# A change to a kernel

A Trainium2 kernel in raw Bass. Each change is traced through the code before it is run; then its result is given, and at the end why.

## The inputs

From the reference program:

~~~python
D_MODEL = 1024
BATCH = 1
SEQ = 512
DEPTH = 2
N_MIXERS = 2
N_LAYERS_A = (DEPTH + N_MIXERS - 1) // N_MIXERS
N_LAYERS_B = DEPTH // N_MIXERS
LRU_WIDTH = D_MODEL
LRU_HEADS = 4
LRU_HEAD_DIM = LRU_WIDTH // LRU_HEADS
CONV_WIDTH = 4
LRU_C = 8.0
MIN_RAD = 0.9
MAX_RAD = 0.999
POOL_WINDOWS = (2, 4, 8, 16)
POOL_GROUPS = len(POOL_WINDOWS)
POOL_GROUP_DIM = D_MODEL // POOL_GROUPS
D_FF = 4 * D_MODEL
N_MOD = 6
EPS = 1e-6
GRID_W = 64
HEAD_DIM = 64
NA_HEADS = 6
NA_WIN_H = 8
NA_WIN_W = 16
A_WIDTH = NA_HEADS * HEAD_DIM
MLA_HEADS = 6
MLA_Q_RANK = 256
MLA_KV_RANK = 128
MLA_NOPE = 64
MLA_ROPE = 32
MLA_QK = MLA_NOPE + MLA_ROPE
MLA_V = 64
B_WIDTH = MLA_HEADS * MLA_V
ROPE_THETA = 10000.0
Q_BLOCK = 128
CONV_GROUPS = 4
CONV_CH = CONV_GROUPS * HEAD_DIM
CONV_W = 3
C_WIDTH = CONV_CH
D_MIX = A_WIDTH + B_WIDTH + C_WIDTH
IN_SIZES = (A_WIDTH, A_WIDTH, A_WIDTH, MLA_Q_RANK, MLA_KV_RANK, MLA_ROPE, C_WIDTH, C_WIDTH, C_WIDTH)
IN_COLS = sum(IN_SIZES)
N_EXPERTS = 16
def setup_inputs(seed=0):
    out = dict(first_inputs(seed))
    for name, value in second_inputs(seed + 1).items():
        if name != "x":
            out[name + "_2"] = value
    return out
def setup_inputs(seed=0):
    import zlib
    import numpy as np
    out = dict(_drawn_inputs(seed))
    spreads = {}
    factors = {'lru_b_y': 3.88,
     'lru_b_in': 2.736,
     'lru_conv_b': 2.758,
     'lru_b_a': 8.0,
     'lru_b_x': 8.0,
     'lru_b_out': 3.597,
     'q_norm_a_2': 4.64,
     'k_norm_a_2': 5.401,
     'cq_norm_2': 4.184,
     'q_norm_b_2': 4.882,
     'k_norm_b_2': 4.885,
     'b_router_2': 5.633}
    for name, (base, spread) in spreads.items():
        noise = np.random.default_rng([zlib.crc32(name.encode()), seed]).standard_normal(out[name].shape)
        drawn = base * np.exp(spread * noise) if base else spread * noise
        out[name] = jnp.asarray(drawn.astype(out[name].dtype))
    for name, factor in factors.items():
        out[name] = (out[name] * factor).astype(out[name].dtype)
    return out
~~~

## The kernel

This version passes the check below. Parts that the changes do not touch are left out, as marked.

~~~python
from contextlib import ExitStack
import concourse.bass as bass
from concourse import mybir
F32 = mybir.dt.float32
U32 = mybir.dt.uint32
ACT = mybir.ActivationFunctionType
ALU = mybir.AluOpType
AX = mybir.AxisListType
P = 128
D = 1024
S = 512
KC = D // P
TC = S // P
FF = 4096
FC = FF // P
DEPTH = 2
EPS = 1e-6
WINDOWS = (2, 4, 8, 16)
PAD = 16
GRID = 64
NA_HEADS, HD = 6, 64
A_W = NA_HEADS * HD
RPB_H, RPB_W = 15, 31
TOEP = 2 * GRID - 1
B_HEADS, QK, NOPE, ROPE, VD = 6, 96, 64, 32, 64
QR, KVR = 256, 128
CONV = 256
EXPERTS, CAP, EFF = 16, 64, 1024
SLOT = 4096
GELU_C = 0.7978845608028654
VROWS = 35
DVE_LAYER = 173
ROW_A = dict(norm_mix_g=0, norm_ffn_g=16, lru_b_y=32, lru_b_in=40, lru_conv_w=48, lru_conv_b=80,
             lru_b_a=88, lru_b_x=96, lru_lambda=104, lru_b_out=112, pool_scale=120)
B_MOD, B_FINAL, B_C, B_ROWS = 0, 96, 104, 112
G_MIX, G_FFN, G_OUT, G_CQ, G_CKV, G_CONV, G_QA, G_KA = 0, 8, 16, 24, 26, 27, 33, 34
C_ID, C_FLIP, C_MASK, C_COS, C_SIN, C_INV, C_N = 0, 128, 256, 320, 384, 448, 512
class Chain:
    def __init__(self, eng, sem):
        self.eng, self.sem, self.n, self.loops = eng, sem, 0, []
    def value(self):
        v = self.n
        for reg, per in self.loops:
            v = reg * per + v
        return v
    def __call__(self, ins):
        self.n += 1
        ins.then_inc(self.sem, 1)
        self.eng.wait_ge(self.sem, self.value())
    def enter(self, reg, per):
        self.loops.append((reg, per))
        return self.n
    def leave(self, n0, count):
        reg, per = self.loops.pop()
        assert self.n - n0 == per, (self.n - n0, per)
        self.n = n0 + per * count
class Settle:
    def __init__(self, eng, sem):
        self.eng, self.sem = eng, sem
    def __call__(self):
        self.eng.sem_inc(self.sem, 1)
    def wait_ge(self, sem, value):
        self.eng.wait_ge(sem, value)
        if not isinstance(value, int):
            self()
def R1_IN(s, f):
    if s:
        return 16 * (f + 1)
    return 16 * (f + 1) + (112 if f >= 2 else 0) + (48 if f >= 7 else 0)
def one(ap):
    return ap.rearrange("p a n -> p (a n)")
def program(nc, a, out):
    with ExitStack() as ctx:
        def sb(name, shape, dt=F32):
            return ctx.enter_context(nc.sbuf_tensor(name, shape, dt))
        def sem(name):
            return ctx.enter_context(nc.semaphore(name))
        arena = sb("arena", [P, 50176])
        def at(lo, n, pat=None, **kw):
            v = arena[:, lo:lo + n]
            return v.rearrange(pat, **kw) if pat else v
        ps = ctx.enter_context(nc.psum_tensor("ps", [P, 8, 512], F32))
# ... lines 83 to 89 left out
        modc = sb("modc", [P, 96])
# ... lines 91 to 115 left out
        R = 32768
# ... lines 117 to 123 left out
        W = R + 11776
# ... lines 125 to 163 left out
        toep = nc.dram_tensor("toep", (DEPTH, NA_HEADS * RPB_H * TOEP), F32, kind="Internal").ap()
        xn_dram = nc.dram_tensor("xn_rows", (S, D), F32, kind="Internal").ap()
# ... lines 166 to 168 left out
        names = """const_in vecB_in vecA_in vec2_in x_in toep_zero rpb_in toep_out
          vec_T vec_cols xr_T x_done cond_t cond mod_sum mod_ps mod_cols
          sq_done ss_done inv_done rstd_done hn_part h_done
          lam lru_const
# ... lines 173 to 183 left out
        sm = {n: sem(n) for n in names}
# ... lines 185 to 192 left out
        F_FFN = ([3, 3, 3, 2], [8, 7, 7, 6])
        O_FFN = (0, 1)
        R1_FILLS = (12, 11, 11, 10)
        USES = [9, 9, 17, 17, 18, 18]
# ... lines 197 to 205 left out
            def fill(s, dst, src):
                if fills[s] >= 1:
                    sp.wait_ge(r1_used[s], fills[s])
                fills[s] += 1
                sp.dma_start(dst, src).then_inc(r1_in[s], 16)
            def k_rows(w, c0, c1, k0=0, k1=KC):
                return w.rearrange("(k p) n -> p k n", p=P)[:, k0:k1, c0:c1]
            def slot(s, k):
                return ring1[s].rearrange("p (k n) -> p k n", k=k)
# ... lines 215 to 231 left out
            def ffn(l):
                f0, o = F_FFN[l], O_FFN[l]
                settle()
                with sp.Fori(0, 2) as i:
                    for b in range(4):
                        s = (o + b) % 4
                        sp.wait_ge(r1_used[s], i + f0[s])
                        sp.dma_start(slot(s, KC), a["ffn_w1"][l].rearrange("(k p) n -> p k n", p=P)
                                     [:, :, bass.ds(i * 2048 + 512 * b, 512)]).then_inc(r1_in[s], 16)
                settle()
                with sp.Fori(0, 2) as i:
                    for b in range(4):
                        s = (o + b) % 4
                        sp.wait_ge(r1_used[s], i + (f0[s] + 2))
                        sp.dma_start(slot(s, FC), a["ffn_w2"][l].rearrange("(k p) n -> p k n", p=P)
                                     [:, :, bass.ds(i * 512 + P * b, P)]).then_inc(r1_in[s], 16)
# ... lines 248 to 273 left out
                def bias_tiles(h, i):
                    src = toep[bass.ds(l, 1), bass.ds(h * (RPB_H * TOEP), RPB_H * TOEP)]
                    for q in range(2):
                        view = bass.AP(src.tensor, src.offset + (1 - q) * TOEP, [[1, GRID], [1, 13 * TOEP + GRID]])
                        sp.dma_start(bias[i][q * GRID:(q + 1) * GRID].rearrange("p r n -> p (r n)")
                                     [:, 0:13 * TOEP + GRID], view).then_inc(bias_in[i], 16)
# ... lines 280 to 310 left out
                def half(e):
                    return e // 2 if isinstance(e, int) else pair_i
# ... lines 313 to 321 left out
        def _(act):
            settle = Settle(act, sm["settled"])
            def A(out, in_, *args, **kw):
                if settling:
                    settle()
                return nc.scalar.activation(out, in_, *args, **kw)
# ... lines 328 to 342 left out
            def second_vectors(l):
                o = l * VROWS
                for n, r, k in (("norm_mix_2", G_MIX, 8), ("norm_ffn_2", G_FFN, 8), ("out_norm_2", G_OUT, 8),
                                ("cq_norm_2", G_CQ, 2), ("ckv_norm_2", G_CKV, 1)):
                    act.dma_start(vrow[o + r:o + r + k, 2, :],
                                  a[n][l].rearrange("(r p) -> r p", p=P)).then_inc(sm["vec2_in"], 16)
                act.dma_start(vrow[o + G_CONV:o + G_CONV + 6, 2, :],
                              a["conv_w_2"][l].rearrange("w (r p) -> (w r) p", p=P)).then_inc(sm["vec2_in"], 16)
                for n, r in (("q_norm_a_2", G_QA), ("k_norm_a_2", G_KA)):
                    for i in range(2):
                        act.dma_start(vrow[o + r:o + r + 1, 2, HD * i:HD * i + HD],
                                      a[n][l:l + 1, :]).then_inc(sm["vec2_in"], 16)
# ... lines 355 to 362 left out
            def second_tables():
# ... lines 364 to 374 left out
                for l in range(DEPTH):
                    act.dma_start(toep[l].rearrange("(r c) -> r c", c=TOEP), toep_sb[0:90, l, 0:TOEP]).then_inc(sm["toep_out"], 16)
            def norm(u):
                for k in range(KC):
                    act.wait_ge(sm["x_done"], 8 * u + k + 1)
                    A(squares[u][:, k, :], xT[:, k, :], ACT.Square).then_inc(sm["sq_done"], 1)
                act.wait_ge(sm["inv_done"], u + 1)
                A(tmp[1], tmp[0], ACT.Sqrt).then_inc(sm["rstd_done"], 1)
                if u == 4:
                    return
                l, g, sh = u // 2, 5 + u, (0, 3)[u % 2]
                for k in range(KC):
                    act.wait_ge(sm["hn_part"], 8 * u + k + 1)
                    dst = hp[:, k, PAD:] if u == 2 else hT[:, k, :]
                    A(dst, hT[:, k, :], ACT.Identity, scale=small[:, g, k:k + 1],
                      bias=modc[:, l * 48 + sh * 8 + k:l * 48 + sh * 8 + k + 1]).then_inc(sm["h_done"], 1)
            norm(0)
            second_tables()
            settling.append(1)
# ... lines 394 to 405 left out
            def x_in(c, b):
                act.wait_ge(sm["xi_ps"], c + 1)
                A(one(xr[:, bass.ds(c, 1), 3:515]), ps[:, b, :], ACT.Identity,
                  bias=vA[:, bass.ds(c + 40, 1)]).then_inc(sm["xi_sb"], 1)
            def gates(c, j):
                t, n0 = tmp[2 + j], c * 3
                act.wait_ge(sm["gate_ps"], c + 1)
                A(t, ps[:, 2 + 2 * j, :], ACT.Tanh, scale=0.5, bias=small[:, 3, bass.ds(c, 1)]).then_inc(sm["gate_act"], 1)
                act.wait_ge(sm["gate_act"], n0 + 1)
                A(one(xr[:, bass.ds(c, 1), 0:512]), t, ACT.Tanh, scale=small[:, 10, bass.ds(c, 1)],
                  bias=small[:, 10, bass.ds(c, 1)]).then_inc(sm["gate_act"], 1)
                act.wait_ge(sm["gate_free"], c + 1)
                A(tmp[4 + j], ps[:, 3 + 2 * j, :], ACT.Tanh, scale=0.5, bias=small[:, 4, bass.ds(c, 1)]).then_inc(sm["gate_act"], 1)
# ... lines 419 to 435 left out
            def ffn(l):
                with act.Fori(0, 2) as i:
                    for b, j in ((b, j) for b in range(4) for j in range(4)):
                        c = i * 16 + (4 * b + j)
                        act.wait_ge(sm["f1_ps"], c + (l * 32 + 1))
                        if j == 3:
                            act.sem_inc(r1_used[(O_FFN[l] + b) % 4], 1)
                        act.wait_ge(sm["u_free"], c + (l * 32 + 3))
                        A(tmp[2 + j % 2], ps[:, j, :], ACT.Relu).then_inc(sm["relu_done"], 1)
            norm(1)
            ffn(0)
            norm(2)
            norm(3)
            ffn(1)
            norm(4)
            act.wait_ge(sm["toep_out"], 32)
            with act.Fori(0, DEPTH) as l:
# ... lines 453 to 456 left out
                def norm2(w):
                    for t in range(TC):
                        if w == 1:
                            act.wait_ge(sm["x_added"], l * 8 + (2 * t + 2))
                        A(xn[:, t, :], x_tok[:, t, :], ACT.Square, accum_out=st[:, t:t + 1]).then_inc(sm["n_ss"], 1)
                    act.wait_ge(sm["n_inv"], l * 2 + (w + 1))
                    A(st[:, 8:12], st[:, 4:8], ACT.Sqrt).then_inc(sm["n_rstd"], 1)
                    for k in range(KC):
                        act.wait_ge(sm["xt_ps"], l * 16 + (8 * w + k + 1))
                        A(hnT[:, k, :], ps[:, 4 + k % 2, :], ACT.Copy,
                          scale=gain[:, (G_MIX, G_FFN)[w] + k:(G_MIX, G_FFN)[w] + k + 1]).then_inc(sm["hn_ready"], 1)
# ... lines 468 to 473 left out
                def head_root(i):
                    act.wait_ge(sm["qk_ss"], l * 2 + (i + 1))
                    A(st[:, 48:96], st[:, 48:96], ACT.Sqrt).then_inc(sm["qk_r"], 1)
# ... lines 477 to 503 left out
                def stage(kind, p, dp, steps):
                    for i in steps:
                        act.wait_ge(sm["st_T"], l * 18 + p * (2, 4)[kind] + ((0, 6)[kind] + (2, 4)[kind] * dp + i + 1))
                        if kind == 0:
                            for rows, h in ((slice(0, P), 0),) if i == 0 else ((slice(0, HD), 0), (slice(HD, P), 1)):
                                ins = A((qT, kT)[i][rows, h, :], ps[rows, 4 + i, :], ACT.Copy,
                                        scale=gain[rows, G_QA + i:G_QA + i + 1])
                            ins.then_inc(sm["st_copied"], 1)
                        else:
                            A((qT, kT)[i // 2][0:QK, i % 2, :], ps[0:QK, 4 + i % 2, :], ACT.Copy).then_inc(sm["st_copied"], 1)
                    if steps[-1] == (1, 3)[kind]:
                        act.sem_inc(sm["stage_free"], 1)
# ... lines 516 to 534 left out
                    with act.Fori(0, 2) as p:
                        pair(kind, p, (kind, p, 1))
                    pair(kind, 2, (1, 0, 0) if kind == 0 else None)
                act.wait_ge(sm["m_ss"], l + 1)
                A(st[:, 16:24], st[:, 16:24], ACT.Sqrt).then_inc(sm["m_r"], 1)
                for c in range(6):
                    act.wait_ge(sm["mt_ps"], l * 6 + (c + 1))
                    A(hnT[:, c, :], ps[:, 4 + c % 2, :], ACT.Copy, scale=gain[:, G_OUT + c:G_OUT + c + 1]).then_inc(sm["mt_copied"], 1)
                norm2(1)
                act.dma_start(out_t, x_tok).then_inc(sm["acc_saved"], 16)
                act.wait_ge(sm["xn_done"], l * 8 + 8)
                act.dma_start(xn_dram.rearrange("(t p) d -> p t d", p=P), xn).then_inc(sm["xn_saved"], 16)
                act.wait_ge(sm["lg_max"], l + 1)
                A(lg.rearrange("p t e -> p (t e)"), lg.rearrange("p t e -> p (t e)"), ACT.Exp).then_inc(sm["lg_exp"], 1)
                with act.Fori(0, EXPERTS // 2) as i:
                    for b in range(2):
                        n = l * 16 + i * 2 + b
                        act.wait_ge(sm["g_ps"], n + 1)
                        if b == 0:
                            act.sem_inc(r2_used[1], 1)
                        A(hidt[b], ps[:, 2 * b, :], ACT.Tanh, scale=0.5).then_inc(sm["g_tanh"], 1)
                        act.wait_ge(sm["ht_ps"], n + 1)
                        A(hT2[b].rearrange("p k n -> p (k n)"), ps[:, 4, :], ACT.Copy).then_inc(sm["ht_copied"], 1)
                act.wait_ge(sm["put_free"], l * 16 + 18)
                act.dma_start(x_tok, out_t).then_inc(sm["x_ready"], 16)
            act.wait_ge(sm["x_ready"], 48)
        @block.vector
        def _(dve):
            V = nc.vector
            chain = Chain(dve, sm["dve_step"])
            settle = Settle(dve, sm["settled"])
            mul, add, sub = ALU.mult, ALU.add, ALU.subtract
            chain(V.memset(ones[:, :], 1.0))
            V.memset(toep_sb[:, :, :], 0.0).then_inc(sm["toep_zero"], 1)
            dve.wait_ge(sm["vec_T"], 1)
            V.tensor_copy(vB[:, :], ps[:, 5, 0:B_ROWS]).then_inc(sm["vec_cols"], 1)
            for k in range(KC):
                dve.wait_ge(sm["xr_T"], k + 1)
                V.tensor_copy(xT[:, k, :], ps[:, k % 4, :]).then_inc(sm["x_done"], 1)
            dve.wait_ge(sm["vec_cols"], 1)
            dve.wait_ge(sm["cond_t"], 1)
            cond = small[:, 5 + 8, :]
            chain(V.scalar_tensor_tensor(small[:, 14, :], small[:, 0, :], 1.0, vB[:, B_C:B_C + 8], add, mul))
            V.tensor_scalar(cond, small[:, 14, :], 0.5, None, mul).then_inc(sm["cond"], 1)
            dve.wait_ge(sm["cond"], 1)
            dve.wait_ge(sm["vec_T"], 2)
            V.tensor_copy(vA[:, :], ps[:, 4, 0:P]).then_inc(sm["vec_cols"], 1)
            dve.wait_ge(sm["vec_cols"], 2)
            dve.wait_ge(sm["lam"], 2)
            e, z, z2, q = small[:, 2, :], small[:, 11, :], small[:, 12, :], small[:, 14, :]
            chain(V.tensor_scalar(z, e, 2.0, None, add))
            chain(V.reciprocal(z, z))
            chain(V.tensor_tensor(z, z, e, mul))
            chain(V.tensor_tensor(z2, z, z, mul))
            chain(V.tensor_scalar(q, z2, 1.0 / 15, None, mul))
            for n in (13, 11, 9, 7, 5, 3):
                chain(V.scalar_tensor_tensor(q, q, 1.0 / n, z2, add, mul))
            chain(V.scalar_tensor_tensor(q, q, 1.0, z, add, mul))
            chain(V.tensor_scalar(z2, vA[:, 104:112], -1.0, 0.0, mul, ALU.max))
            chain(V.scalar_tensor_tensor(z, q, 2.0, z2, mul, add))
            V.tensor_scalar(small[:, 10, :], z, -2.0, None, mul).then_inc(sm["lru_const"], 1)
            for j in range(2):
                for half in range(2):
                    dve.wait_ge(r1_in[2 * j + half], 16)
                    w = ring1[2 * j + half].rearrange("p (k n) -> p k n", k=4)
                    for kk in range(4):
                        k = 4 * half + kk
                        if k == 0:
                            ins = V.tensor_scalar(acc0[j], w[:, kk, :], cond[:, 0:1], None, mul)
                        else:
                            ins = V.scalar_tensor_tensor(acc0[j], w[:, kk, :], cond[:, k:k + 1], acc0[j], mul, add)
                        if kk == 3:
                            ins.then_inc(r1_used[2 * j + half], 1)
                            dve.wait_ge(r1_used[2 * j + half], 1)
                        else:
                            chain(ins)
            def mod_columns(n):
                l, j = divmod(n, 6)
                dve.wait_ge(sm["mod_ps"], n + 1)
                V.tensor_tensor(modc[:, 8 * n:8 * n + 8], ps[:, 7, 8 * n:8 * n + 8], vB[:, 8 * n:8 * n + 8], add) \
                    .then_inc(sm["mod_cols"], 1)
                if j in (1, 4):
                    dve.wait_ge(sm["mod_cols"], n + 1)
                    u = 2 * l + (j == 4)
                    g = (0, 16)[j == 4] + 8 * l
                    V.scalar_tensor_tensor(small[:, 5 + u, :], modc[:, 8 * n:8 * n + 8], 1.0, vA[:, g:g + 8], add, mul) \
                        .then_inc(sm["gain_done"], 1)
            def mean_square(u):
                dve.wait_ge(sm["ss_done"], u + 1)
                chain(V.tensor_scalar(tmp[0], ps[:, 6, :], 1.0 / D, EPS, mul, add))
                V.reciprocal(tmp[0], tmp[0]).then_inc(sm["inv_done"], 1)
            def norm(u):
                if u >= 1:
                    mean_square(u)
                dve.wait_ge(sm["rstd_done"], u + 1)
                for k in range(KC):
                    if u < 4:
                        V.tensor_tensor(hT[:, k, :], xT[:, k, :], tmp[1], mul).then_inc(sm["hn_part"], 1)
                    else:
                        V.scalar_tensor_tensor(hT[:, k, :], xT[:, k, :], vB[:, B_FINAL + k:B_FINAL + k + 1],
                                               tmp[1], mul, mul).then_inc(sm["fin_done"], 1)
            mean_square(0)
            mod_columns(0)
            mod_columns(1)
            dve.wait_ge(sm["gain_done"], 1)
            V.memset(xr[:, :, 0:3], 0.0)
            norm(0)
            with dve.Fori(0, 2) as i:
                n0 = chain.enter(i, 4)
                for b in range(4):
                    c, t = i * 4 + b, tmp[2 + b % 2]
                    g = one(gelu_b[:, bass.ds(c, 1), :])
                    dve.wait_ge(sm["y_sq"], c + 1)
                    chain(V.tensor_scalar(t, t, 0.044715, 1.0, mul, add))
                    V.tensor_tensor(t, t, g, mul).then_inc(sm["y_arg"], 1)
                    dve.wait_ge(sm["y_tanh"], c + 1)
                    V.scalar_tensor_tensor(g, t, 1.0, g, add, mul)
                chain.leave(n0, 2)
            mod_columns(2)
            dve.wait_ge(sm["vec_T"], 3)
            V.tensor_copy(v2[:, :], ps[:, 4, 0:DEPTH * VROWS]).then_inc(sm["vec_cols"], 1)
            def conv(c):
                dve.wait_ge(sm["xi_sb"], c + 1)
                o = one(xc[:, bass.ds(c, 1), :])
                chain(V.tensor_scalar(o, one(xr[:, bass.ds(c, 1), 0:512]), vA[:, bass.ds(c + 48, 1)],
                                      vA[:, bass.ds(c + 80, 1)], mul, add))
                for w in range(1, 4):
                    ins = V.scalar_tensor_tensor(o, one(xr[:, bass.ds(c, 1), w:w + 512]), vA[:, bass.ds(c + (48 + 8 * w), 1)],
                                                 o, mul, add)
                    if w < 3:
                        chain(ins)
                    else:
                        ins.then_inc(sm["conv_done"], 1)
            def recur(h, j):
                c = h * 2 + j
                T = one(xr[:, bass.ds(c, 1), 0:512])
                v = one(gate_v[:, bass.ds(c, 1), :])
                dve.wait_ge(sm["gate_ps"], h * 2 + 2)
                dve.wait_ge(sm["gate_act"], c * 3 + 3)
                V.scalar_tensor_tensor(v, tmp[4 + j], 1.0, one(xc[:, bass.ds(c, 1), :]), add, mul) \
                    .then_inc(sm["gate_free"], 1)
                dve.wait_ge(sm["gate_free"], c + 3)
                chain(V.tensor_scalar(tmp[0], T, -1.0, 1.0, mul, add))
                chain(V.reciprocal(tmp[0], tmp[0]))
                V.tensor_tensor(v, v, tmp[0], mul)
                chain(V.scalar_tensor_tensor(one(xc[:, bass.ds(c, 1), :]), T, 1.0, tmp[0], add, mul))
                V.tensor_scalar(T, T, -1.0, 1e-30, mul, ALU.max).then_inc(sm["neg_done"], 1)
            conv(0)
            conv(1)
            with dve.Fori(0, 2) as h:
                n0 = chain.enter(h, 12)
                conv(h * 2 + 2)
                conv(h * 2 + 3)
                dve.wait_ge(sm["conv_done"], h * 2 + 4)
                recur(h, 0)
                recur(h, 1)
                chain.leave(n0, 2)
            mod_columns(3)
            conv(6)
            conv(7)
            dve.wait_ge(sm["conv_done"], 8)
            for h in (2, 3):
                recur(h, 0)
                recur(h, 1)
            mod_columns(4)
            with dve.Fori(0, KC) as c:
                n0 = chain.enter(c, 2)
                h, v = one(xr[:, bass.ds(c, 1), 0:512]), one(gate_v[:, bass.ds(c, 1), :])
                dve.wait_ge(sm["sqrt_done"], c + 1)
                chain(V.tensor_tensor(v, v, h, mul))
                chain(V.tensor_tensor_scan(h, one(xc[:, bass.ds(c, 1), :]), v, 0.0, mul, add))
                V.scalar_tensor_tensor(one(hT[:, bass.ds(c, 1), :]), h, 0.5, one(gelu_b[:, bass.ds(c, 1), :]), mul, mul).then_inc(sm["z_done"], 1)
                chain.leave(n0, KC)
            for c in range(KC):
                dve.wait_ge(sm["wo_ps"], c + 1)
                t = tmp[2 + c % 2]
                chain(V.tensor_scalar(t, ps[:, c % 4, :], vA[:, 112 + c:113 + c], modc[:, 16 + c:17 + c], add, mul))
                V.tensor_tensor(xT[:, c, :], xT[:, c, :], t, add).then_inc(sm["x_done"], 1)
            for s in (1, 2):
                dve.sem_inc(r1_used[s], 1)
            def ffn(l):
                with dve.Fori(0, 8) as i:
                    for j in range(4):
                        c = i * 4 + j
                        dve.wait_ge(sm["relu_done"], c + (32 * l + 1))
                        V.tensor_tensor(one(u2[:, bass.ds(c, 1), :]), tmp[2 + j % 2], ps[:, j, :], mul).then_inc(sm["u_free"], 1)
                if l == 0:
                    mod_columns(6)
                    mod_columns(7)
                    mod_columns(8)
                with dve.Fori(0, 2) as i:
                    for b in range(4):
                        c = i * 4 + b
                        x = one(xT[:, bass.ds(c, 1), :])
                        dve.wait_ge(sm["f2_ps"], c + (8 * l + 1))
                        dve.sem_inc(r1_used[(O_FFN[l] + b) % 4], 1)
                        V.scalar_tensor_tensor(x, ps[:, b, :], modc[:, bass.ds(c + (48 * l + 40), 1)], x, mul, add) \
                            .then_inc(sm["x_done"], 1)
            mod_columns(5)
            norm(1)
            ffn(0)
            mod_columns(9)
            mod_columns(10)
            chain(V.tensor_tensor(small[:, 9, :], modc[:, 64:72], vA[:, 120:128], mul))
            V.memset(hp[:, :, 0:PAD], 0.0)
            for i in range(2):
                V.memset(pw[i][:, :, 0:PAD], 0.0)
            norm(2)
            for g, win in enumerate(WINDOWS):
                dve.wait_ge(sm["h_done"], 16 + 2 * g + 2)
                if g >= 1:
                    dve.wait_ge(sm["pool_done"], g)
                src = x0 = hp[:, 2 * g:2 * g + 2, :]
                w, n = 1, 0
                while w < win:
                    dst = pw[n % 2]
                    chain(V.tensor_tensor(dst[:, :, PAD:], src[:, :, PAD:], src[:, :, PAD - w:PAD + S - w], add))
                    src, w, n = dst, 2 * w, n + 1
                inv = const[:, C_INV + 16 * g:C_INV + 16 * g + 16].unsqueeze(1).to_broadcast([P, 2, 16])
                V.scalar_tensor_tensor(hT[:, 2 * g:2 * g + 2, 16:], src[:, :, PAD + 16:], 1.0 / win,
                                       x0[:, :, PAD + 16:], mul, sub)
                chain(V.tensor_tensor(src[:, :, PAD:PAD + 16], src[:, :, PAD:PAD + 16], inv, mul))
                V.tensor_tensor(hT[:, 2 * g:2 * g + 2, 0:16], src[:, :, PAD:PAD + 16], x0[:, :, PAD:PAD + 16], sub) \
                    .then_inc(sm["pool_done"], 1)
            for c in range(KC):
                dve.wait_ge(sm["wp_ps"], c + 1)
                V.scalar_tensor_tensor(xT[:, c, :], ps[:, c % 4, :], small[:, 9, c:c + 1], xT[:, c, :], mul, add) \
                    .then_inc(sm["x_done"], 1)
            dve.sem_inc(r1_used[0], 1)
            mod_columns(11)
            norm(3)
            ffn(1)
            norm(4)
            for t in range(TC):
                for half in range(2):
                    n = 2 * t + half
                    dve.wait_ge(sm["fin_T"], n + 1)
                    ins = V.tensor_copy(x_tok[:, t, 512 * half:512 * half + 512], ps[:, n % 4, :])
                    ins.then_inc(sm["fin_copied"], 1)
            dve.wait_ge(sm["fin_copied"], 8)
            chain(V.memset(st[:, 156:157], 0.0))
            V.tensor_copy(st[:, 157:158], st[:, 156:157]).then_inc(sm["x_ready"], 16)
            with dve.Fori(0, DEPTH) as l:
                c0 = chain.enter(l, DVE_LAYER)
                gain = st[:, 96:96 + VROWS]
                def norm2(w):
                    dve.wait_ge(sm["n_ss"], l * 8 + (4 * w + 4))
                    chain(V.tensor_scalar(st[:, 4:8], st[:, 0:4], 1.0 / D, EPS, mul, add))
                    V.reciprocal(st[:, 4:8], st[:, 4:8]).then_inc(sm["n_inv"], 1)
                    dve.wait_ge(sm["n_rstd"], l * 2 + (w + 1))
                    for t in range(TC):
                        V.tensor_scalar(xn[:, t, :], x_tok[:, t, :], st[:, 8 + t:9 + t], None, mul).then_inc(sm["xn_done"], 1)
                norm2(0)
                dve.wait_ge(sm["proj_copied"], l * 16 + 16)
                chain(V.tensor_tensor(p3sq, p3[:, :, 0:384], p3[:, :, 0:384], mul))
                V.tensor_reduce(st[:, 16:20], p3sq[:, :, 0:QR], AX.X, add)
                chain(V.tensor_reduce(st[:, 20:24], p3sq[:, :, QR:], AX.X, add))
                V.tensor_scalar(st[:, 16:20], st[:, 16:20], 1.0 / QR, EPS, mul, add)
                chain(V.tensor_scalar(st[:, 20:24], st[:, 20:24], 1.0 / KVR, EPS, mul, add))
                V.reciprocal(st[:, 16:24], st[:, 16:24]).then_inc(sm["c_ss"], 1)
                dve.wait_ge(sm["c_r"], l + 1)
                for t in range(TC):
                    V.tensor_scalar(p3[:, t, 0:QR], p3[:, t, 0:QR], st[:, 24 + t:25 + t], None, mul)
                    V.tensor_scalar(p3[:, t, QR:384], p3[:, t, QR:384], st[:, 28 + t:29 + t], None, mul).then_inc(sm["c_normed"], 1)
                for h in range(B_HEADS):
                    ins = V.tensor_copy(kb[:, :, h, NOPE:], p3[:, :, 384:416])
                ins.then_inc(sm["kr_copied"], 1)
                qa12 = qk.rearrange("p t (h d) -> p (t h) d", d=HD)
                chain(V.tensor_tensor(normsq, qk.rearrange("p t d -> p (t d)"), qk.rearrange("p t d -> p (t d)"), mul))
                chain(V.tensor_reduce(st[:, 48:96], normsq.rearrange("p (h d) -> p h d", d=HD), AX.X, add))
                chain(V.tensor_scalar(st[:, 48:96], st[:, 48:96], 1.0 / HD, EPS, mul, add))
                V.reciprocal(st[:, 48:96], st[:, 48:96]).then_inc(sm["qk_ss"], 1)
                dve.wait_ge(sm["qk_r"], l * 2 + 1)
                chain(V.tensor_tensor(qa12, qa12, st[:, 48:96].unsqueeze(2).to_broadcast([P, 48, HD]), mul))
                dve.wait_ge(sm["p2_copied"], l * 16 + 16)
                sq = normsq[:, 0:2304]
                for i, x in enumerate((qb, kb)):
                    flat = x.rearrange("p t h d -> p (t h d)")
                    chain(V.tensor_tensor(sq, flat, flat, mul))
                    chain(V.tensor_reduce(st[:, 48 + 24 * i:72 + 24 * i], sq.rearrange("p (h d) -> p h d", d=QK), AX.X, add))
                chain(V.tensor_scalar(st[:, 48:96], st[:, 48:96], 1.0 / QK, EPS, mul, add))
                V.reciprocal(st[:, 48:96], st[:, 48:96]).then_inc(sm["qk_ss"], 1)
                dve.wait_ge(sm["qk_r"], l * 2 + 2)
                for i, x in enumerate((qb, kb)):
                    v = x.rearrange("p t h d -> p (t h) d")
                    chain(V.tensor_tensor(v, v, st[:, 48 + 24 * i:72 + 24 * i].unsqueeze(2).to_broadcast([P, 24, QK]), mul))
                    g = qkg[:, i, bass.ds(l, 1), :].to_broadcast([P, 24, QK])
                    chain(V.tensor_tensor(v, v, g, mul))
                    x1, x2 = x[:, :, :, NOPE:NOPE + 16], x[:, :, :, NOPE + 16:]
                    cos = const[:, C_COS:C_COS + 64].rearrange("p (t n) -> p t n", t=TC).unsqueeze(2).to_broadcast([P, TC, B_HEADS, 16])
                    sin = const[:, C_SIN:C_SIN + 64].rearrange("p (t n) -> p t n", t=TC).unsqueeze(2).to_broadcast([P, TC, B_HEADS, 16])
                    V.tensor_tensor(ropet[0], x1, cos, mul)
                    V.tensor_tensor(ropet[1], x2, sin, mul)
                    V.tensor_tensor(ropet[2], x2, cos, mul)
                    chain(V.tensor_tensor(ropet[3], x1, sin, mul))
                    V.tensor_tensor(x1, ropet[0], ropet[1], sub)
                    ins = V.tensor_tensor(x2, ropet[2], ropet[3], add)
                    if i == 0:
                        chain(ins)
                    else:
                        ins.then_inc(sm["qk_normed"], 1)
                V.memset(cu[:, :, 0:1], 0.0)
                V.memset(cu[:, :, 513:514], 0.0)
                for j in range(2):
                    dve.wait_ge(sm["conv_copied"], l * 6 + (3 * j + 3))
                    chain(V.tensor_tensor(cu[:, j, 1:513], cv[:, 4 + j, :], cv[:, j, :], mul))
                    w = [gain[:, G_CONV + 2 * k + j:G_CONV + 2 * k + j + 1] for k in range(3)]
                    chain(V.tensor_scalar(oc[:, j, :], cu[:, j, 0:512], w[0], None, mul))
                    chain(V.scalar_tensor_tensor(oc[:, j, :], cu[:, j, 1:513], w[1], oc[:, j, :], mul, add))
                    chain(V.scalar_tensor_tensor(oc[:, j, :], cu[:, j, 2:514], w[2], oc[:, j, :], mul, add))
                    chain(V.tensor_tensor(oc[:, j, :], oc[:, j, :], cv[:, 2 + j, :], mul))
                    V.tensor_tensor(cvs[:, j, :], oc[:, j, :], oc[:, j, :], mul).then_inc(sm["conv_sq"], 1)
                dve.wait_ge(sm["conv_sq"], l * 2 + 2)
                V.memset(kT[HD:P, 0, :], 0.0)
                V.memset(kT[0:HD, 1, :], 0.0).then_inc(sm["conv_out"], 1)
                dve.wait_ge(sm["cs_ps"], l + 1)
                chain(V.tensor_scalar(cvs[:, 0, :], ps[:, 6, :], 1.0 / CONV, EPS, mul, add))
                V.reciprocal(cvs[:, 0, :], cvs[:, 0, :]).then_inc(sm["c_inv"], 1)
                dve.wait_ge(sm["c_rstd"], l + 1)
                V.scalar_tensor_tensor(oc[:, 0, :], oc[:, 0, :], gain[:, G_OUT + 6:G_OUT + 7], cvs[:, 1, :], mul, mul)
                chain(V.scalar_tensor_tensor(oc[:, 1, :], oc[:, 1, :], gain[:, G_OUT + 7:G_OUT + 8], cvs[:, 1, :], mul, mul))
                def heads(kind):
# ... lines 857 to 860 left out
                        def out_tile(i):
                            hh, t = divmod(i, 4)
                            dve.wait_ge(sm["o_ps"], n + (i + 1))
                            if kind == 0:
                                dst = one(qk[:, t:t + 1, bass.ds(p * 128 + 64 * hh, 64)])
                            else:
                                dst = one(qb[:, t, bass.ds(p * 2 + hh, 1), 0:VD])
                            V.tensor_scalar(dst, ps[:, 6 + i % 2, 0:64], st[:, 144 + i:145 + i], None, mul) \
                                .then_inc(sm["o_done"], 1)
# ... lines 870 to 980 left out
        def _(pe):
# ... lines 982 to 994 left out
            tr(ps[:, 4, 0:P], vrow[:, 0, :], ident).then_inc(sm["vec_T"], 1)
            def mod_sum(n):
                src = acc0[n] if n < 2 else mod_acc[n % 2]
                if n >= 1:
                    pe.wait_ge(sm["mod_cols"], n)
                if n < 2:
                    pe.wait_ge(r1_used[2 * n + 1], 1)
                else:
                    pe.wait_ge(sm["mod_sum"], n - 1)
                for k in range(KC):
                    ins = mm(ps[:, 7, 8 * n + k:8 * n + k + 1], src[:, P * k:P * k + P], ones[:, 0:1], start=True, stop=True)
                ins.then_inc(sm["mod_ps"], 1)
            def norm(u):
                for k in range(KC):
                    pe.wait_ge(sm["sq_done"], 8 * u + k + 1)
                    ins = mm(ps[:, 6, :], ones[:, :], squares[u][:, k, :], start=(k == 0), stop=(k == KC - 1))
                ins.then_inc(sm["ss_done"], 1)
            def dense(name, slots, fill, u, freed, base=0):
                if u is None:
                    pe.wait_ge(r1_in[slots[0]], 16 * (fill + 1))
                    w = ring1[slots[0]].rearrange("p (k n) -> p k n", k=KC)
                    for k in range(KC):
                        pe.wait_ge(sm["z_done"], k + 1)
                        for c in range(4):
                            ins = mm(ps[:, c, :], w[:, k, P * c:P * c + P], hT[:, k, :], start=(k == 0), stop=(k == KC - 1))
                            if k == KC - 1:
                                ins.then_inc(sm[name], 1)
                for c in range(4 if u is None else 0, KC):
                    s = slots[c // 4]
                    if c % 4 == 0:
                        pe.wait_ge(r1_in[s], 16 * (fill + 1))
                    if c >= 4:
                        pe.wait_ge(sm[freed], base + c - 3)
                    w = ring1[s].rearrange("p (k n) -> p k n", k=KC)
                    for k in range(KC):
                        if c == 0:
                            pe.wait_ge(sm["h_done"], 8 * u + k + 1)
                        ins = mm(ps[:, c % 4, :], w[:, k, P * (c % 4):P * (c % 4) + P], hT[:, k, :],
                                 start=(k == 0), stop=(k == KC - 1))
                    ins.then_inc(sm[name], 1)
            norm(0)
            mod_sum(0)
            mod_sum(1)
            dense("y_ps", (0, 1), 1, 0, "y_sb")
            mod_sum(2)
            n = DEPTH * VROWS
            pe.wait_ge(sm["vec2_in"], 16 * DEPTH * 10)
            tr(ps[:, 4, 0:n], vrow[0:n, 2, :], ident[0:n, 0:n]).then_inc(sm["vec_T"], 1)
            pe.wait_ge(sm["y_sb"], 8)
            pe.wait_ge(sm["vec_cols"], 3)
            def x_in(c):
                s = 2 + c // 4
                if c % 4 == 0:
                    pe.wait_ge(r1_in[s], 32)
                if c >= 2:
                    pe.wait_ge(sm["xi_sb"], c - 1)
                w = ring1[s].rearrange("p (k n) -> p k n", k=KC)
                for k in range(KC):
                    ins = mm(ps[:, c % 2, :], w[:, k, P * (c % 4):P * (c % 4) + P], hT[:, k, :],
                             start=(k == 0), stop=(k == KC - 1))
                ins.then_inc(sm["xi_ps"], 1)
            wg = ring1[0].rearrange("p (g h i n) -> p g h i n", g=2, h=4, i=2)
            def gates(c):
                h, j = divmod(c, 2)
                if c == 0:
                    pe.wait_ge(r1_in[0], R1_IN(0, 2))
                pe.wait_ge(sm["conv_done"], 2 * h + 2)
                if c >= 2:
                    pe.wait_ge(sm["gate_act"], 3 * (c - 1))
                for g in range(2):
                    for i in range(2):
                        ins = mm(ps[:, 2 + 2 * (c % 2) + g, :], wg[:, g, h, i, P * j:P * j + P], xc[:, 2 * h + i, :],
                                 start=(i == 0), stop=(i == 1))
                ins.then_inc(sm["gate_ps"], 1)
            x_in(0)
            x_in(1)
            for h in range(4):
                for j in range(2):
                    if h < 3:
                        x_in(2 * h + 2 + j)
                for j in range(2):
                    gates(2 * h + j)
                if h == 1:
                    mod_sum(3)
            mod_sum(4)
            pe.wait_ge(sm["gate_act"], 24)
            dense("wo_ps", (1, 2), 2, None, "x_done", 8)
            def ffn(l):
                f0, o = F_FFN[l], O_FFN[l]
                def first(i):
                    for b in range(4):
                        s = (o + b) % 4
                        pe.wait_ge(r1_in[s], i * 16 + R1_IN(s, f0[s]))
                        w = ring1[s].rearrange("p (k n) -> p k n", k=KC)
                        for j in range(4):
                            pe.wait_ge(sm["u_free"], i * 16 + (32 * l + 4 * b + j + 1))
                            for k in range(KC):
                                if b == 0 and j == 0:
                                    pe.wait_ge(sm["h_done"], 8 * (2 * l + 1) + k + 1)
                                ins = mm(ps[:, j, :], w[:, k, P * j:P * j + P], hT[:, k, :], start=(k == 0), stop=(k == KC - 1))
                            ins.then_inc(sm["f1_ps"], 1)
                if l == 0:
                    first(0)
                    mod_sum(6)
                    first(1)
                    mod_sum(7)
                    mod_sum(8)
                else:
                    with pe.Fori(0, 2) as i:
                        first(i)
                pe.wait_ge(sm["u_free"], 32 * l + 36)
                with pe.Fori(0, 2) as i:
                    for b in range(4):
                        s = (o + b) % 4
                        pe.wait_ge(r1_in[s], i * 16 + R1_IN(s, f0[s] + 2))
                        pe.wait_ge(sm["x_done"], i * 4 + (16 + 16 * l + b - 3))
                        w = ring1[s].rearrange("p (k n) -> p k n", k=FC)
                        for f in range(FC):
                            ins = mm(ps[:, b, :], w[:, f, :], u2[:, f, :], start=(f == 0), stop=(f == FC - 1))
                        ins.then_inc(sm["f2_ps"], 1)
            mod_sum(5)
            norm(1)
            ffn(0)
            mod_sum(9)
            mod_sum(10)
            norm(2)
            pe.wait_ge(r1_in[0], R1_IN(0, 7))
            wp = ring1[0][:, 0:2048].rearrange("p (g i n) -> p g i n", g=4, i=2)
            for c in range(KC):
                g, j = divmod(c, 2)
                pe.wait_ge(sm["pool_done"], g + 1)
                if c >= 4:
                    pe.wait_ge(sm["x_done"], 24 + c - 3)
                for i in range(2):
                    ins = mm(ps[:, c % 4, :], wp[:, g, i, P * j:P * j + P], hT[:, 2 * g + i, :], start=(i == 0), stop=(i == 1))
                ins.then_inc(sm["wp_ps"], 1)
            mod_sum(11)
            norm(3)
            ffn(1)
            norm(4)
            for t in range(TC):
                for half in range(2):
                    n = 2 * t + half
                    if n >= 4:
                        pe.wait_ge(sm["fin_copied"], n - 3)
                    for k in range(4):
                        pe.wait_ge(sm["fin_done"], 4 * half + k + 1)
                        ins = tr(ps[:, n % 4, P * k:P * k + P], hT[:, 4 * half + k, P * t:P * t + P], ident)
                    ins.then_inc(sm["fin_T"], 1)
            pe.wait_ge(sm["gains_in"], 16 * 8)
            with pe.Fori(0, DEPTH) as l:
                def norm2(w):
                    pe.wait_ge(sm["xn_done"], l * 8 + (4 * w + 4))
                    for k in range(KC + w):
                        if k >= 2:
                            pe.wait_ge(sm["hn_ready"], l * 16 + (8 * w + k - 1))
                        if k < KC:
                            for t in range(TC):
                                ins = tr(ps[:, 4 + k % 2, P * t:P * t + P], xn[:, t, P * k:P * k + P], ident)
                            ins.then_inc(sm["xt_ps"], 1)
                        if w == 1 and k >= 1:
                            pe.wait_ge(sm["hn_ready"], l * 16 + (8 + k))
                            ins = mm(ps[0:EXPERTS, 6, :], wr_l[:, k - 1, :], hnT[:, k - 1, :], start=(k == 1), stop=(k == KC))
                    if w == 1:
                        ins.then_inc(sm["lg_ps"], 1)
                def landed(s, n):
                    pe.wait_ge(r2_in[s], l * R2_IN[s] + 16 * n)
                def used(s, name, value):
                    pe.wait_ge(sm[name], value)
                    pe.sem_inc(r2_used[s], 1)
                norm2(0)
                pe.wait_ge(sm["hn_ready"], l * 16 + 8)
                for j in range(4):
                    n = 384 if j < 3 else 416
                    landed(j, 2 if j < 3 else 1)
                    w = ring2[j][:, 0:KC * n].rearrange("p (k n) -> p k n", k=KC)
                    for t in range(TC):
                        if j >= 1:
                            pe.wait_ge(sm["proj_copied"], l * 16 + (4 * j + t - 3))
                        for k in range(KC):
                            ins = mm(ps[:, t, 0:n], hnT[:, k, P * t:P * t + P], w[:, k, :], start=(k == 0), stop=(k == KC - 1))
                        ins.then_inc(sm["proj_ps"], 1)
                pe.wait_ge(sm["c_normed"], l * 4 + 4)
                for i in range(3):
                    for t in range(TC):
                        ins = tr(ps[:, 4 + i, P * t:P * t + P], p3[:, t, P * i:P * i + P], ident)
                    ins.then_inc(sm["ct_ps"], 1)
                pe.wait_ge(sm["ct_copied"], l * 3 + 3)
                for t in range(TC):
                    for i in range(4):
                        if t == 0:
                            pe.wait_ge(sm["proj_copied"], l * 16 + (13 + i))
                        else:
                            pe.wait_ge(sm["p2_copied"], l * 16 + (4 * t + i - 3))
                        if i < 2:
                            for k in range(2):
                                ins = mm(ps[:, i, 0:288], cT[:, k, P * t:P * t + P], ring2[1 + k][:, 3072 + 288 * i:3360 + 288 * i],
                                         start=(k == 0), stop=(k == 1))
                        else:
                            ins = mm(ps[:, i, 0:384], cT[:, 2, P * t:P * t + P], ring2[0][:, 3072 + 384 * (i - 2):3456 + 384 * (i - 2)],
                                     start=True, stop=True)
                        ins.then_inc(sm["p2_ps"], 1)
                for c in range(6):
                    s, j = divmod((0, 4, 2, 1, 5, 3)[c], 3)
                    s += 4
                    if c < 2:
                        landed(s, 1)
                    if c >= 4:
                        pe.wait_ge(sm["conv_copied"], l * 6 + (c - 3))
                    w = ring2[s][:, 0:3072].rearrange("p (k n) -> p k n", k=KC)
                    for k in range(KC):
                        ins = mm(ps[:, 4 + c % 4, :], w[:, k, P * j:P * j + P], hnT[:, k, :], start=(k == 0), stop=(k == KC - 1))
                    ins.then_inc(sm["conv_ps"], 1)
                pe.wait_ge(sm["conv_sq"], l * 2 + 2)
                for s, name, value in ((0, "p2_ps", l * 16 + 16), (1, "p2_ps", l * 16 + 16),
                                       (2, "p2_ps", l * 16 + 16), (4, "conv_ps", l * 6 + 6), (5, "conv_ps", l * 6 + 6)):
                    used(s, name, value)
                for j in range(2):
                    ins = mm(ps[:, 6, :], ones[:, :], cvs[:, j, :], start=(j == 0), stop=(j == 1))
                ins.then_inc(sm["cs_ps"], 1)
                def stage(kind, p, dp, steps):
                    m = l * 18 + p * (2, 4)[kind] + (0, 6)[kind] + (2, 4)[kind] * dp
                    for i in steps:
                        if i == 0:
                            pe.wait_ge(sm["staged"], l * 12 + p * 2 + (6 * kind + 2 * dp + 2))
                        if i >= 2:
                            pe.wait_ge(sm["st_copied"], m + (i - 1))
                        for t in range(TC):
                            if kind == 0:
# ... lines 1224 to 1233 left out
                    def scores(i):
                        hh, t = divmod(i, 4)
                        if kind == 0:
                            q, k = qT[:, 0], kT[:, hh]
                        else:
                            q, k = (x[0:QK, hh] for x in (qT, kT))
                        mm(ps[:, i % 2, :], q[:, P * t:P * t + P], k, start=True, stop=True).then_inc(sm["s_ps"], 1)
# ... lines 1241 to 1317 left out
                        def halves(bank, lhs, s, first, last):
                            if s < 2 or s >= 6:
                                r2 = l * R2_IN[s] + i * 16 + R2_BASE[s]
                            else:
                                r2 = l * R2_IN[s] + i * 32 + (16 * b + R2_BASE[s])
                            pe.wait_ge(r2_in[s], r2)
                            wv = ring2[s].rearrange("p (k n) -> p k n", k=4)
                            for k in range(4):
                                for half in range(2):
                                    ins = mm(ps[CAP * half:CAP * half + CAP, bank, :], lhs(k), wv[:, k, 512 * half:512 * half + 512],
                                             start=(first and k == 0), stop=(last and k == 3))
                            return ins
# ... lines 1330 to 1346 left out
        def _(pool):
            G = nc.gpsimd
# ... lines 1349 to 1353 left out
            def mod_blocks(l, j0, pairs, done):
                with pool.Fori(0, pairs) as i:
                    n0 = chain.enter(i, 28)
                    for b in range(2):
                        n = 6 * l + j0 + b
                        col = i * (2 * D) + (j0 + b) * D
                        def load(k):
                            pool.dma_start(mod_in[k % 2], a["w_mod"][l][P * k:P * k + P, bass.ds(col, D)]) \
                                .then_inc(mod_in_s[k % 2], 16)
# ... lines 1363 to 1365 left out
                        for k in range(KC):
# ... lines 1367 to 1373 left out
                            if k > 0:
# ... lines 1375 to 1377 left out
                                else:
                                    ins.then_inc(sm["mod_sum"], 1)
                    chain.leave(n0, pairs)
            mod_blocks(0, 2, 2, 0)
# ... lines 1382 to 1402 left out
                def gather(e, b, k):
                    G.tensor_copy(get_c[b][:, :], get_i[0:CAP, e:e + 1] if isinstance(e, int) else get_i[0:CAP, bass.ds(e, 1)]) \
                        .then_inc(sm["get_col"], 1)
                    waits.wait_ge(sm["get_col"], k)
                    G.indirect_dma_start(out=xg[b][0:CAP], out_offset=None, in_=xn_dram,
                                         in_offset=bass.IndirectOffsetOnAxis(ap=get_c[b][:, 0:1], axis=0)).then_inc(got[b], 16)
                def scatter(e, b):
                    n = l * 16 + e
                    G.tensor_copy(put_c[b][:, :], put_i[:, e:e + 1] if isinstance(e, int) else put_i[:, bass.ds(e, 1)]) \
                        .then_inc(sm["put_col"], 1)
                    waits.wait_ge(sm["put_col"], n + 1)
                    waits.wait_ge(sm["ye_done"], n + 1)
                    G.indirect_dma_start(out=out_rows, out_offset=bass.IndirectOffsetOnAxis(ap=put_c[b][:, 0:1], axis=0),
                                         in_=ye[b], in_offset=None, compute_op=add).then_inc(put[b], 16)
                def scattered(e, b):
                    waits.wait_ge(put[b], l * 128 + 16 + (e - b) * 8)
                    pool.sem_inc(sm["put_free"], 1)
# ... lines 1420 to 1449 left out
_INS = ["x", "c", "w_mod", "b_mod", "norm_mix_g", "norm_ffn_g", "lru_w_y", "lru_b_y", "lru_w_in", "lru_b_in",
# ... lines 1451 to 1455 left out
def kernel(**inputs):
# ... lines 1457 to 1461 left out
    for name in _INS:
        arr = np.ascontiguousarray(inputs[name])
        arrays[f"in_{name}"] = arr
        aps[name] = nc.dram_tensor(f"in_{name}", arr.shape, mybir.dt.from_np(arr.dtype), kind="ExternalInput").ap()
    arrays["consts"] = constants()
    aps["consts"] = nc.dram_tensor("consts", (P, C_N), F32, kind="ExternalInput").ap()
    out = nc.dram_tensor("out", (1, S, D), F32, kind="ExternalOutput").ap()
# ... lines 1469 to 1472 left out
~~~

## The check

Each version is built for the chip and then run in the instruction-level simulator with its race detector on. The run must end, and the outputs must be finite and agree with the reference within bounds. A version can fail by a data race, a semaphore race, a deadlock, NaN or inf, wrong values, a read of memory that it has not written, or a refusal by the build. The simulator fills memory that was never written with NaN and refuses most reads of bytes that still belong to an earlier tile. The race detector takes semaphore waits and drains, with what follows from them, as order. Queue order serves between TensorE's matmuls and transposes, except in the row-tile case below; on another engine it does not order a compute instruction's write after an earlier compute instruction's read, whatever the distance. It also counts as data races, when nothing orders them, two engines on one PSUM bank and 32-partition quadrant, reads included; two matmuls from different row tiles of one tiling mode into one bank and quadrant; and two Pool instructions in which different Q7 cores both read or both write the same 16 partitions, the cores being counted from each operand's start partition. A wait on an engine's compute instruction covers its earlier compute instructions. Most reads of SBUF or PSUM bytes last written under another tensor's name are refused, padding included.

## Change 1, to the kernel above

~~~diff
--- before.py
+++ after.py
@@ -624,7 +624,7 @@
                 chain(V.tensor_scalar(tmp[0], ps[:, 6, :], 1.0 / D, EPS, mul, add))
                 V.reciprocal(tmp[0], tmp[0]).then_inc(sm["inv_done"], 1)
             def norm(u):
-                if u >= 1:
+                if u not in (0, 2):
                     mean_square(u)
                 dve.wait_ge(sm["rstd_done"], u + 1)
                 for k in range(KC):
@@ -722,6 +722,8 @@
                     mod_columns(6)
                     mod_columns(7)
                     mod_columns(8)
+                else:
+                    mod_columns(11)
                 with dve.Fori(0, 2) as i:
                     for b in range(4):
                         c = i * 4 + b
@@ -733,13 +735,14 @@
             mod_columns(5)
             norm(1)
             ffn(0)
-            mod_columns(9)
-            mod_columns(10)
+            mean_square(2)
             chain(V.tensor_tensor(small[:, 9, :], modc[:, 64:72], vA[:, 120:128], mul))
             V.memset(hp[:, :, 0:PAD], 0.0)
             for i in range(2):
                 V.memset(pw[i][:, :, 0:PAD], 0.0)
             norm(2)
+            mod_columns(9)
+            mod_columns(10)
             for g, win in enumerate(WINDOWS):
                 dve.wait_ge(sm["h_done"], 16 + 2 * g + 2)
                 if g >= 1:
@@ -761,7 +764,6 @@
                 V.scalar_tensor_tensor(xT[:, c, :], ps[:, c % 4, :], small[:, 9, c:c + 1], xT[:, c, :], mul, add) \
                     .then_inc(sm["x_done"], 1)
             dve.sem_inc(r1_used[0], 1)
-            mod_columns(11)
             norm(3)
             ffn(1)
             norm(4)
@@ -1102,6 +1104,7 @@
                 else:
                     with pe.Fori(0, 2) as i:
                         first(i)
+                    mod_sum(11)
                 pe.wait_ge(sm["u_free"], 32 * l + 36)
                 with pe.Fori(0, 2) as i:
                     for b in range(4):
@@ -1115,9 +1118,9 @@
             mod_sum(5)
             norm(1)
             ffn(0)
+            norm(2)
             mod_sum(9)
             mod_sum(10)
-            norm(2)
             pe.wait_ge(r1_in[0], R1_IN(0, 7))
             wp = ring1[0][:, 0:2048].rearrange("p (g i n) -> p g i n", g=4, i=2)
             for c in range(KC):
@@ -1128,7 +1131,6 @@
                 for i in range(2):
                     ins = mm(ps[:, c % 4, :], wp[:, g, i, P * j:P * j + P], hT[:, 2 * g + i, :], start=(i == 0), stop=(i == 1))
                 ins.then_inc(sm["wp_ps"], 1)
-            mod_sum(11)
             norm(3)
             ffn(1)
             norm(4)
~~~

### Trace

1. Hunks in order.
- DVE `norm(u)`: `mean_square(u)` is skipped for u 0 and 2 (bank 6, `tmp[0]`, `inv_done`).
- DVE `ffn(1)`: new `mod_columns(11)` between its loops (bank 7, `modc[:, 88:96]`, `mod_cols`).
- DVE after `ffn(0)`: `mean_square(2)` is placed first, and `mod_columns(9)`, `(10)` move behind `norm(2)` (`modc[:, 72:88]`, `small[:, 8]`).
- DVE after the pool mixer: `mod_columns(11)` goes.
- PE: `mod_sum(11)` moves into `ffn(1)` between its loops, and `norm(2)` precedes `mod_sum(9)`, `(10)`.

2. Does the reorder around norm 2 deadlock? PE `norm(2)` needs `sq_done` 17..24 from ACT, which needs `x_done` 17..24 from DVE `ffn(0)`. PE gives `ss_done` 3, DVE `mean_square(2)` gives `inv_done` 3, ACT gives `rstd_done` 3, and DVE `norm(2)` runs. PE `mod_sum(9)` waits `mod_cols` 9, given by `mod_columns(8)` in `ffn(0)`. `mod_sum(10)` waits `mod_cols` 10, given by `mod_columns(9)` after `norm(2)`. The chain has no cycle.

3. Do gains arrive in time? ACT norm 2 reads `small[:, 7]` (n=7) and `modc[:, 48:56]` (n=6), both written in `ffn(0)`; its `hn_part` wait covers them. ACT norm 3 reads `small[:, 8]` (n=10) and `modc[:, 72:80]` (n=9); `hn_part` 25 comes from a DVE instruction after `mod_columns(10)`. That closes the gains.

4. `chain(V.tensor_tensor(small[:, 9, :], modc[:, 64:72], ...))` used to follow the wait `mod_cols` 11 in `mod_columns(10)`. Is n=8 still complete? `mean_square(2)` waits on its own chained instruction, later than `mod_columns(8)`, and a wait covers earlier instructions. Ordered.

5. The memsets of `hp` and `pw` now follow `mean_square(2)`. `ss_done` 3 comes after PE's `ffn(0)` matmuls, so those reads are over. Their reader, the pooling loop, waits `h_done` 18, reached through `hn_part`, which follows the memsets on DVE. `tmp[0]` was last read by ACT norm 1, covered by `rstd_done` 2. Clean.

6. `mod_sum(11)` in `ffn(1)`: it waits `mod_cols` 11 (from `mod_columns(10)`) and `mod_sum` 10 from Pool, then writes bank 7, columns 88..95. DVE reads them after `mod_ps` 12. The second loop uses banks 0..3, so no bank clash arises. `mod_blocks` is partly left out; its order in n is not changed by the diff.

7. Who reads n=11? In DVE `ffn(1)` the second loop has `V.scalar_tensor_tensor(x, ps[:, b, :], modc[:, bass.ds(c + (48 * l + 40), 1)], ...)`: c=0 reads column 88, c=3 column 91, c=7 column 95. `mod_columns(11)` writes 88..95 immediately before. With j=5, the branch `if j in (1, 4)` and its `dve.wait_ge(sm["mod_cols"], n + 1)` do not run. Formerly `norm(3)`, with its chained `mean_square(3)`, lay between.

8. Could `dve.wait_ge(sm["f2_ps"], c + (8 * l + 1))`, value 9 at c=0, order the pair by way of PE? Before that matmul, PE waits:
- `u_free` 68, from the last `V.tensor_tensor` into `u2`, which precedes `mod_columns(11)`;
- `r1_in`, whose w2 load SP gates by `r1_used`, incremented by ACT after `f1_ps` in the first phase;
- `x_done` at i=0: 29, 30, 31, 32, all given by the pool mixer's residual adds.
None follows the write of `modc[:, 88:96]`. Nobody waits `mod_cols` 12 on the printed path. So c=0..3 are uncovered.

9. Middle and last trips: c=4 needs `f2_ps` 13, whose PE group waited `x_done` 33, from the c=0 update issued after `mod_columns(11)`. From c=4 to c=7 the write is covered. The gap is c=0..3.

10. Does DVE queue order serve instead? The Trainium skill on VectorE says the DRAIN does not make a same-engine read-after-write safe, and that a [P,1] statistic used as the next op's per-partition scalar was read stale. The c=0 operand has exactly that form. `dve.sem_inc(r1_used...)` is sequencer work and signals no completion of the write. Contrast `ffn(0)`: it reads columns 40..47, n=5, written before `norm(1)` and covered by its chain.

11. Weighing: the norm 2 reorder stands up. The unordered write and read of `modc[:, 88:92]` exists on every schedule, since no semaphore path joins them. Stale values are only a possible consequence; the race detector should report the missing order first. The forecast is a data race on `modc` in DVE `ffn(1)`.

Verdict before the run: it fails with a data race (chance of passing: 5 in 100).

### Result

The version failed with a data race.

~~~text
RaceCondition: Single-core race (core 0)
READ(modc) without proper synchronization with prior op WRITE(modc) which is DVE instruction #353, but this READ is only synchronized with DVE instructions through #352.
Prior Instruction I-2821 : DVE TensorTensor wait:S[mod_ps]>=12 out=[dt.float32@modc_set+88:[[96, 128], [1, 8]]] in=[dt.float32@ps_set+3672:[[4096, 128], [1, 8]], dt.float32@vB_set+88:[[112, 128], [1, 8]]] op=AluOpType.add  update:S[mod_cols]++1
Current Instruction I-2841 : DVE TensorScalarPtr out=[dt.float32@arena_set:R[DVE_tmp_2839][[50176, 128], [1, 512]]] in=[dt.float32@ps_set:[[4096, 128], [1, 512]], dt.float32@modc_set:R[DVE_tmp_2846][[96, 128], [1, 1]], dt.float32@arena_set:R[DVE_tmp_2839][[50176, 128], [1, 512]]] op0=AluOpType.mult reverse0=False op1=AluOpType.add reverse1=False apply_transpose=False is_tensor_scalar_addr=False is_scalar_tensor_tensor=True is_tensor_tensor_scan=False negate_second_output=False  update:S[x_done]++1
~~~

## Trying a fix

Step 8 found it: DVE #353 is `mod_columns(11)` writing `modc` columns 88 to 95, and I-2841, the first residual update, is ordered only through #352. A wait on `mod_cols` 12 between them must supply the missing order.

~~~diff
--- before.py
+++ after.py
@@ -725,4 +725,5 @@
                 else:
                     mod_columns(11)
+                    dve.wait_ge(sm["mod_cols"], 12)
                 with dve.Fori(0, 2) as i:
                     for b in range(4):
~~~

The twelve calls of `mod_columns` each raise `mod_cols` once, so 12 is reached exactly when the write completes. The wait precedes the loop and covers all its trips. It needs only DVE's own prior instruction, so it adds no cycle and changes no chain count. Remaining risk lies in left-out lines: a later load or table might reuse `mod_acc`, now read by the moved `mod_sum(11)`. That risk looks small. Chance of passing: 88 in 100.

The patched version passed the check.

The run confirms that the missing order was this version's only fault in the check; the patched version was not run on a chip. The wait for `mod_cols` 12 cures it, and it keeps both the norm 2 reorder and the moved `mod_sum(11)`. The same wait would serve inside that loop, before the residual update, if it were issued in `ffn(1)` only. The try's doubt about `mod_acc` rested on left-out lines, and the pass settles it for the check only.

## Why change 1 failed

The deciding rule is in the message and in the Trainium skill on VectorE: queue order does not make a same-engine read-after-write safe, so a wait or a drain has to cover the write.

In the passing kernel `mod_columns(11)` stood before `norm(3)`, whose `mean_square(3)` waits on a chained DVE instruction issued later, and that covered the write.

Chip harm is unclear and not run. The operand is a per-partition scalar just written, but before `f2_ps` 9 PE runs 32 matmuls of 512 columns after `u_free` 68, which likely lets the write land first; nothing guarantees it.

The trace in hindsight. The forecast was right, and by the real cause. Steps 7 and 8 decided it and hold: column 88 is read at c=0, and no wait behind `f2_ps` 9 follows the write. Recounted, `x_done` reaches 32 after the pool mixer (8+8+8+8), so the first trip's waits for 29 to 32 cannot cover it. The message names one pair, at b=0; c=1 to 3 rest on the trace's arithmetic. Step 6 rests partly on the left-out `mod_blocks`. The patched version keeps the norm 2 reorder and the moved `mod_sum(11)` and passes, so what step 6 left open is settled for the check.

To carry over. When a producer is moved closer to its consumer on the same VectorE queue, list the waits and drains that used to order them, and trace whether any that remains depends on the moved write at every trip, the first included.
